# A change to a kernel

A Trainium2 kernel in raw Bass. Each change is traced through the code before it is run; then its result is given, and at the end why.

## The inputs

From the reference program:

~~~python
D_MODEL = 1024
BATCH = 1
SEQ = 256
DEPTH = 4
N_MIXERS = 3
FOX_HEADS = 16
FOX_HEAD_DIM = D_MODEL // FOX_HEADS
Q_BLOCK = 128
S5_GROUP = 16
S5_GROUPS = D_MODEL // S5_GROUP
S5_STATE = 64
SCAN_CHUNK = 128
POOL_WINDOWS = (2, 4, 8, 16)
POOL_GROUP = D_MODEL // len(POOL_WINDOWS)
D_FF = ((8 * D_MODEL + 3 * 256 - 1) // (3 * 256)) * 256
DN_ALPHA = (2.0 * DEPTH) ** 0.25
DN_BETA = (8.0 * DEPTH) ** -0.25
LN_EPS = 1e-5
N_FOX = (DEPTH + 2) // 3
N_S5 = (DEPTH + 1) // 3
N_POOL = DEPTH // 3
kernel_name = "fox_s5_pool_interleaved_deepnorm"
_drawn_inputs = setup_inputs
def setup_inputs(seed: int = 0) -> dict:
    key = jax.random.key(seed)
    ks = jax.random.split(key, 32)
    f32 = jnp.float32
    def nrm(k, shape, sc):
        return jax.random.normal(k, shape, f32) * sc
    d = D_MODEL
    a_im_base = math.pi * jnp.arange(S5_STATE, dtype=f32)
    return {
        "x": nrm(ks[0], (BATCH, SEQ, d), 1.0),
        "ln_g": 1.0 + nrm(ks[1], (DEPTH, 2, d), 0.02),
        "ln_b": nrm(ks[2], (DEPTH, 2, d), 0.02),
        "fox_w_qkv": nrm(ks[3], (N_FOX, d, 3 * d), d ** -0.5),
        "fox_w_f": nrm(ks[4], (N_FOX, d, FOX_HEADS), 0.1 * d ** -0.5),
        "fox_b_f": jax.random.uniform(ks[5], (N_FOX, FOX_HEADS), f32, 1.0, 6.0),
        "fox_w_o": nrm(ks[6], (N_FOX, d, d), DN_BETA * d ** -0.5),
        "s5_w_in": nrm(ks[7], (N_S5, d, d), d ** -0.5),
        "s5_a_re": -0.5 + nrm(ks[8], (N_S5, S5_GROUPS, S5_STATE), 0.01),
        "s5_a_im": a_im_base + nrm(ks[9], (N_S5, S5_GROUPS, S5_STATE), 0.01),
        "s5_log_dt": jax.random.uniform(ks[10], (N_S5, S5_GROUPS), f32, math.log(1e-3), math.log(1e-1)),
        "s5_b_re": nrm(ks[11], (N_S5, S5_GROUPS, S5_STATE, S5_GROUP), (2 * S5_GROUP) ** -0.5),
        "s5_b_im": nrm(ks[12], (N_S5, S5_GROUPS, S5_STATE, S5_GROUP), (2 * S5_GROUP) ** -0.5),
        "s5_c_re": nrm(ks[13], (N_S5, S5_GROUPS, S5_GROUP, S5_STATE), S5_STATE ** -0.5),
        "s5_c_im": nrm(ks[14], (N_S5, S5_GROUPS, S5_GROUP, S5_STATE), S5_STATE ** -0.5),
        "s5_d": nrm(ks[15], (N_S5, d), 1.0),
        "s5_w_glu": nrm(ks[16], (N_S5, d, 2 * d), DN_BETA * d ** -0.5),
        "s5_b_glu": nrm(ks[17], (N_S5, 2 * d), 0.02),
        "pool_w_in": nrm(ks[18], (N_POOL, d, d), d ** -0.5),
        "pool_w_grp": nrm(ks[19], (N_POOL, len(POOL_WINDOWS), POOL_GROUP, POOL_GROUP), POOL_GROUP ** -0.5),
        "pool_scale": 1.0 + nrm(ks[20], (N_POOL, d), 0.02),
        "pool_w_out": nrm(ks[21], (N_POOL, d, d), DN_BETA * d ** -0.5),
        "ffn_w1": nrm(ks[22], (DEPTH, d, D_FF), d ** -0.5),
        "ffn_w3": nrm(ks[23], (DEPTH, d, D_FF), d ** -0.5),
        "ffn_w2": nrm(ks[24], (DEPTH, D_FF, d), DN_BETA * D_FF ** -0.5),
    }
def setup_inputs(seed=0):
    import zlib
    import numpy as np
    out = dict(_drawn_inputs(seed))
    spreads = {}
    factors = {'fox_w_f': 37.087,
     's5_a_re': 64.0,
     's5_a_im': 64.0,
     's5_log_dt': 64.0,
     's5_b_re': 64.0,
     's5_b_im': 64.0,
     's5_c_re': 64.0,
     's5_c_im': 64.0,
     's5_b_glu': 28.294,
     'pool_scale': 76.324}
    for name, (base, spread) in spreads.items():
        noise = np.random.default_rng([zlib.crc32(name.encode()), seed]).standard_normal(out[name].shape)
        drawn = base * np.exp(spread * noise) if base else spread * noise
        out[name] = __import__('jax').numpy.asarray(drawn.astype(out[name].dtype))
    for name, factor in factors.items():
        out[name] = (out[name] * factor).astype(out[name].dtype)
    return out
~~~

## The kernel

This version passes the check below. Parts that the changes do not touch are left out, as marked.

~~~python
from contextlib import ExitStack
import numpy as np
import concourse.bass as bass
from concourse import mybir
F32 = mybir.dt.float32
F32R = mybir.dt.float32r
I32 = mybir.dt.int32
ALU = mybir.AluOpType
ACT = mybir.ActivationFunctionType
AX_X = mybir.AxisListType.X
P = 128
SEQ = 256
D = 1024
KC = D // P
TM = SEQ // P
HALF = 512
DEPTH = 4
D_FF = 2816
FCH = D_FF // P
HEADS, HD = 16, 64
PAIRS = HEADS // 2
GROUPS, GC, ST = 64, 16, 64
# ... lines 23 to 25 left out
ALPHA = (2.0 * DEPTH) ** 0.25
# ... lines 27 to 29 left out
SPL = 3
T_FOX = KC + 2 * PAIRS + KC
T_S5 = KC + 2 * KC
T_POOL = KC + 2 + KC
T_FFN = 3 * FCH
MIXERS = ("fox", "s5", "pool", "fox")
MIX_TILES = {"fox": T_FOX, "s5": T_S5, "pool": T_POOL}
# ... lines 37 to 48 left out
TWO_PI = (6.28125, 0.0019350051879882812, 3.019916e-07)
MAGIC = 12582912.0
# ... lines 51 to 65 left out
def build(nc, t, layers=DEPTH, last_ffn=True):
# ... lines 67 to 72 left out
    n_ln = 2 * layers
    with ExitStack() as ctx:
        def sb(name, shape, dt=F32):
            return ctx.enter_context(nc.sbuf_tensor(name, shape, dt))
        def sem(name):
            return ctx.enter_context(nc.semaphore(name))
        bank = [ctx.enter_context(nc.psum_tensor(f"bank{i}", [P, HALF], F32)) for i in range(8)]
        cst = sb("cst", [P, C_N])
        raw = sb("raw", [P, RAW, D])
        whi = sb("whi", [P, SPL, D], F32R)
        wlo = sb("wlo", [P, SPL, D], F32R)
        x_tm = sb("x_tm", [P, TM, D])
        xhi = sb("xhi", [P, KC, SEQ], F32R)
        xlo = sb("xlo", [P, KC, SEQ], F32R)
        silu = sb("silu", [P, SEQ])
        hval = sb("hval", [P, SEQ])
        hhi = sb("hhi", [P, 2, SEQ], F32R)
        hlo = sb("hlo", [P, 2, SEQ], F32R)
        ln_col = sb("ln_col", [P, 2, 2 * DEPTH, KC])
        stats = sb("stats", [P, TM, 2, 6])
# ... lines 93 to 98 stand in the diff
        bf = sb("bf", [HEADS, 2])
# ... lines 100 to 108 left out
        ohi, olo = overlay(("ohi", [P, KC, SEQ], F32R), ("olo", [P, KC, SEQ], F32R))
        cosT, sinT = overlay(("cosT", [P, GROUPS, NBLK], F32), ("sinT", [P, GROUPS, NBLK], F32))
        sb("held", [P, 2 * KC * SEQ])
        qa, ka, vt, sc, pT, zg, ones = overlay(
            ("qa", [KQ, HEADS, SEQ], F32), ("ka", [KQ, HEADS, SEQ], F32), ("vt", [P, TM, D], F32),
            ("sc", [P, 2, 3 * P], F32), ("pT", [P, 2, 3 * P], F32), ("zg", [HEADS, 4, SEQ], F32), ("ones", [HEADS, SEQ], F32))
# ... lines 115 to 118 left out
        res = slot[0][:, :].rearrange("p (m d) -> p m d", m=TM)
        xval = slot[4][:, :].rearrange("p (b c) -> p b c", b=4)
        gb = slot[2][:, :].rearrange("p (k d) -> p k d", k=2)
        raw_landed = [sem(f"raw_landed{i}") for i in range(RAW)]
        w_hi, w_lo, w_used = sem("w_hi"), sem("w_lo"), sem("w_used")
# ... lines 124 to 131 stand in the diff
        dve_own, act_own, pool_own = sem("dve_own"), sem("act_own"), sem("pool_own")
        stored = sem("stored")
        gate_ps, gate_z, gate_l, ka_rows, qa_rows = sem("gate_ps"), sem("gate_z"), sem("gate_l"), sem("ka_rows"), sem("qa_rows")
        v_sb, q_sb, k_sb = sem("v_sb"), sem("q_sb"), sem("k_sb")
        s_ps, s_sb, e_sb, p_sb = sem("s_ps"), sem("s_sb"), sem("e_sb"), sem("p_sb")
        pT_ps, pT_sb, o_ps, ohi_sb, olo_sb = sem("pT_ps"), sem("pT_sb"), sem("o_ps"), sem("ohi_sb"), sem("olo_sb")
        prm_act, prm_dve = sem("prm_act"), sem("prm_dve")
# ... lines 139 to 146 left out
        glu_ps, sig_sb, glu_sb = sem("glu_ps"), sem("sig_sb"), sem("glu_sb")
# ... lines 148 to 190 left out
        def _(pool):
# ... lines 192 to 199 left out
            def step(ins):
                own[0] += 1
                ins.then_inc(pool_own, 1)
                pool.wait_ge(pool_own, own[0])
# ... lines 204 to 214 left out
                def r(i, n=1):
                    return slot[0][:, i * G:(i + n) * G]
# ... lines 217 to 282 left out
            for l in range(layers):
# ... lines 284 to 293 left out
                for k in range(2):
# ... lines 295 to 298 left out
                    for q in range(2):
                        pool.dma_start(gb[:, q, :], t["ln_row"][q, n].partition_broadcast(P)).then_inc(gb_landed, 16)
                    if n == 1 and layers > 1:
                        s5_tables()
                    pool.wait_ge(gb_landed, 32 * (n + 1))
# ... lines 304 to 310 stand in the diff
        @block.scalar
        def _(act):
            nxt = [0]
            own = [0]
            def step(ins):
                own[0] += 1
                ins.then_inc(act_own, 1)
                act.wait_ge(act_own, own[0])
            def hi(c, k=0):
                act.wait_ge(raw_landed[c % RAW], 16 * (c // RAW + 1) + 16 * k)
                if c >= SPL:
                    act.wait_ge(w_used, c - SPL + 1 + RAW * k)
                nc.scalar.activation(whi[:, c % SPL, :], raw[:, c % RAW, :], ACT.Copy).then_inc(w_hi, 1)
            def hi_to(c):
# ... lines 325 to 340 stand in the diff
                E0 = FCH * l
# ... lines 342 to 357 left out
                act.wait_ge(w_used, T0 + 3 * c)
                nc.scalar.activation(silu[:, :], bank[4][:, 0:SEQ], ACT.Silu).then_inc(silu_ready, 1)
# ... lines 360 to 366 stand in the diff
                act.wait_ge(gate_z, f + 1)
                step(nc.scalar.activation(zg[:, 2, :], zg[:, 1, :], ACT.Exp, scale=-1.0))
# ... lines 369 to 374 stand in the diff
                E1 = PAIRS * f
                E2 = HEADS * f
                for j in range(PAIRS + 2):
# ... lines 378 to 391 left out
                    if 1 <= j <= PAIRS:
                        for s in range(2):
# ... lines 394 to 396 left out
                            nc.scalar.activation(sc[:, s, P:3 * P], sc[:, s, P:3 * P], ACT.Exp, scale=0.125,
                                                 bias=smx[:, s, 3:4], accum_out=smx[:, s, 5:6]).then_inc(e_sb, 1)
# ... lines 399 to 405 stand in the diff
                for c in range(KC):
                    hi_to(T0 + c + 2)
                    act.wait_ge(wb_ps, 2 * c + 1)
                    nc.scalar.copy(BT[:, 8 * c:8 * c + 4, :], bank[4 + (2 * c) % 4][:, :].rearrange("p (g n) -> p g n", g=4)).then_inc(bt_sb, 1)
# ... lines 410 to 447 left out
                for b in range(4):
                    act.wait_ge(yT_ps, b + 1)
# ... lines 450 to 456 stand in the diff
                        else:
                            act.wait_ge(w_used, T0 + KC + (j + 1) * KC)
                        nc.scalar.activation(slot[1][:, (2 * j + m) * HALF:(2 * j + m + 1) * HALF], bank[4 * j + 2 * m + 1][:, :], ACT.Sigmoid).then_inc(sig_sb, 1)
            def poolmix(l):
                T0 = starts[l]
                act.wait_ge(later_landed, 16 * len(LATER))
                act.wait_ge(pads_zero, 1)
                for c in range(KC):
                    hi_to(T0 + c + 2)
                    act.wait_ge(w_used, T0 + c + 1)
# ... lines 467 to 474 left out
                for c in range(2):
                    hi_to(T0 + KC + c + 2)
                    for e in range(4):
                        q = 4 * c + e
                        if e < 3:
                            act.wait_ge(pg_ps, 3 * c + e + 1)
# ... lines 481 to 494 stand in the diff
                kind = MIXERS[l]
# ... lines 496 to 498 left out
                elif kind == "s5":
# ... lines 500 to 512 stand in the diff
            own = [0]
            V = nc.vector
            def step(ins):
                own[0] += 1
                ins.then_inc(dve_own, 1)
                dve.wait_ge(dve_own, own[0])
            def lo(c, k=0):
                dve.wait_ge(w_hi, c + 1 + RAW * k)
                V.tensor_tensor(wlo[:, c % SPL, :], raw[:, c % RAW, :], whi[:, c % SPL, :].bitcast(F32), ALU.subtract).then_inc(w_lo, 1)
            def lo_to(c):
# ... lines 523 to 576 stand in the diff
                def gate(c, k=0):
                    dve.wait_ge(silu_ready, E0 + c + 1 + 2 * k)
                    dve.wait_ge(w_used, T0 + 3 * c + (1 if c else 2) + RAW * k)
# ... lines 580 to 595 left out
                chunk(FCH - 2)
# ... lines 597 to 603 stand in the diff
                lo_to(T0 + 2)
                dve.wait_ge(gate_ps, f + 1)
                step(V.tensor_scalar(zg[:, 0, :], bank[7][0:HEADS, 0:SEQ], bf[:, f:f + 1], None, ALU.add))
                step(V.tensor_scalar(zg[:, 3, :], zg[:, 0, :], -1.0, None, ALU.mult))
                V.tensor_tensor(zg[:, 1, :], zg[:, 0, :], zg[:, 3, :], ALU.max).then_inc(gate_z, 1)
                step(V.tensor_scalar(zg[:, 3, :], zg[:, 3, :], 0.0, 8.0, ALU.max, ALU.mult))
                step(V.memset(ones[:, :], 1.0))
                dve.wait_ge(gate_l, f + 1)
                step(V.scalar_tensor_tensor(zg[:, 1, :], zg[:, 2, :], 8.0, zg[:, 3, :], ALU.mult, ALU.add))
                step(V.tensor_tensor_scan(zg[:, 0, :], ones[:, :], zg[:, 1, :], 0.0, ALU.mult, ALU.add))
# ... lines 614 to 619 stand in the diff
                for j in range(PAIRS + 2):
# ... lines 621 to 643 left out
                            V.tensor_scalar(smx[:, s, 2:4], smx[:, s, 0:2], -0.125, None, ALU.mult).then_inc(s_sb, 1)
# ... lines 645 to 651 stand in the diff
                step(V.tensor_scalar(a, a, MAGIC, None, ALU.subtract))
                step(V.tensor_scalar(a, a, -127.0, 128.0, ALU.max, ALU.min))
                step(V.scalar_tensor_tensor(b, a, -LN2_HI, x, ALU.mult, ALU.add))
                step(V.scalar_tensor_tensor(b, a, -LN2_LO, b, ALU.mult, ALU.add))
                step(V.tensor_scalar(ci.bitcast(I32), a, 127.0, float(1 << 23), ALU.add, ALU.mult))
                step(V.tensor_scalar(y, b, EXP_C[0], None, ALU.mult))
                for cf in EXP_C[1:] + [1.0]:
                    step(V.scalar_tensor_tensor(y, y, cf, b, ALU.add, ALU.mult))
                step(V.tensor_scalar(y, y, 1.0, None, ALU.add))
                step(V.tensor_tensor(y, y, ci, ALU.mult))
            def cmul(yr, yi, ar, ai, br, bi, t1, t2):
                step(V.tensor_tensor(t1, ar, br, ALU.mult))
                step(V.tensor_tensor(t2, ai, bi, ALU.mult))
                step(V.tensor_tensor(yr, t1, t2, ALU.subtract))
# ... lines 666 to 693 stand in the diff
                    lo_to(T0 + c + 2)
                    dve.wait_ge(wb_ps, 2 * c + 2)
                    V.tensor_copy(BT[:, 8 * c + 4:8 * c + 8, :], bank[5 + (2 * c) % 4][:, :].rearrange("p (g n) -> p g n", g=4)).then_inc(bt_sb2, 1)
                dve.wait_ge(x_ready, TM * 2 * l)
# ... lines 698 to 700 left out
                def r(i):
                    return slot[4][:, i * G:(i + 1) * G]
# ... lines 703 to 745 left out
                for j in range(4):
# ... lines 747 to 750 left out
                    V.tensor_tensor(Hs[:, q, 1:NBLK], rot[:, q, 0:NBLK - 1], tmp0[:, q, 0:NBLK - 1], ALU.add).then_inc(hs_sb, 1)
                dve.wait_ge(y_ps, 4)
                step(V.memset(ones_row, 1.0))
                for b in range(4):
# ... lines 755 to 768 stand in the diff
# ... lines 769 to 794 left out
                V.tensor_tensor(olo[:, c - 1, :], slot[3][:, ((c - 1) % 2) * SEQ:((c - 1) % 2 + 1) * SEQ], ohi[:, c - 1, :].bitcast(F32), ALU.subtract).then_inc(plo_sb, 1)
                for c in range(2):
                    lo_to(T0 + KC + c + 2)
                    for e in range(4):
# ... lines 799 to 836 stand in the diff
                    ins = mm(dst, wl, bhi[:, kc, :], start=False, stop=(i == len(chunks) - 1))
                return ins
            def tm(c, a_hi, a_lo, banks, first, last, done=None):
                s = c % SPL
                for m in range(TM):
                    cols = slice(m * P, (m + 1) * P)
                    for j in range(2):
                        mm(banks[2 * m + j][:, :], a_hi[:, cols], whi[:, s, j * HALF:(j + 1) * HALF], start=first, stop=False)
                    for j in range(2):
                        mm(banks[2 * m + j][:, :], a_hi[:, cols], wlo[:, s, j * HALF:(j + 1) * HALF], start=False, stop=False)
                    for j in range(2):
                        ins = mm(banks[2 * m + j][:, :], a_lo[:, cols], whi[:, s, j * HALF:(j + 1) * HALF], start=False, stop=last)
# ... lines 849 to 870 stand in the diff
                acc = bank[0:4]
                def up(c, k=0, first=False):
                    t0 = T0 + (3 * c - 1 if not first else 0)
# ... lines 874 to 893 stand in the diff
                down(0, first=True)
                up(2)
                down(1)
                with pe.Fori(0, (FCH - 4) // 2) as k:
                    up(3, k)
                    down(2, k)
# ... lines 900 to 916 stand in the diff
                    tq = T0 + KC + 2 * j
                    if j < PAIRS:
                        pe.wait_ge(w_lo, tq + 1)
# ... lines 920 to 950 left out
                    if j >= 2:
# ... lines 952 to 954 left out
                        for s in range(2):
# ... lines 956 to 959 left out
                            ins = mm(o[dst, P:SEQ], vt[:, 1, h * HD:(h + 1) * HD], pT[:, s, SEQ:3 * P], start=False, stop=True)
# ... lines 961 to 976 stand in the diff
                            pe.wait_ge((bt_sb, bt_sb2)[i], c - 1)
                        for g in range(4):
                            ins = nc.tensor.transpose(bank[4 + (2 * c + i) % 4][:, g * P:(g + 1) * P], BT[:, 8 * c + 4 * i + g, :], ident)
                        ins.then_inc(wb_ps, 1)
# ... lines 981 to 1034 left out
                T1 = T0 + KC
                pe.wait_ge(ylo_sb, 4)
                pe.wait_ge(bglu_landed, 16)
                for j in range(2):
                    banks = bank[4 * j:4 * j + 4]
                    for m in range(TM):
                        for v in range(2):
                            mm(banks[2 * m + v][:, :], ones_row, bglu[:, v * D + j * HALF:v * D + (j + 1) * HALF], start=True, stop=False)
                    for c in range(KC):
                        pe.wait_ge(w_lo, T1 + j * KC + c + 1)
                        def done(m, ins):
                            if m == 0:
                                ins.then_inc(glu_ps, 1)
                        ins = tm(T1 + j * KC + c, ohi[:, c, :], olo[:, c, :], banks, False, c == KC - 1, done if c == KC - 1 else None)
# ... lines 1049 to 1060 stand in the diff
                    pe.wait_ge(w_lo, T1 + c + 1)
                    for gl in range(2):
                        gi = 2 * c + gl
                        pe.wait_ge(plo_sb, 2 * gi + 2)
                        for e in range(2):
# ... lines 1066 to 1072 left out
                            else:
# ... lines 1074 to 1083 stand in the diff
            n = 0
# ... lines 1085 to 1101 left out
    def fm(a, c):
        tiles.append(a[:, c * P:(c + 1) * P].reshape(KC, P, P).transpose(1, 0, 2).reshape(P, D))
    def tm(a, kc):
        tiles.append(a[kc * P:(kc + 1) * P, :])
    seen = {"fox": 0, "s5": 0, "pool": 0}
    for l, kind in enumerate(MIXERS):
# ... lines 1108 to 1149 left out
    are, aim, ldt = w["s5_a_re"][0], w["s5_a_im"][0], w["s5_log_dt"][0]
    br, bi = w["s5_b_re"][0], w["s5_b_im"][0]
    cr, ci = (w[k][0].transpose(0, 2, 1) for k in ("s5_c_re", "s5_c_im"))
    ldt = np.broadcast_to(ldt[:, None], are.shape)
# ... lines 1154 to 1181 left out
~~~

## The check

Each version is built for the chip and then run in the instruction-level simulator with its race detector on. The run must end, and the outputs must be finite and agree with the reference within bounds. A version can fail by a data race, a semaphore race, a deadlock, NaN or inf, wrong values, a read of memory that it has not written, or a refusal by the build. The simulator fills memory that was never written with NaN and refuses most reads of bytes that still belong to an earlier tile.

## Change 1, to the kernel above

~~~diff
--- before.py
+++ after.py
@@ -93,6 +93,7 @@
         mv = sb("mv", [P, TM, 2])
         std = sb("std", [P, TM, 1])
         rstd = sb("rstd", [P, TM, 1])
+        nmr = sb("nmr", [P, 1])
         slot = [sb(f"slot{i}", [P, 2 * D]) for i in range(5)]
         smx = sb("smx", [P, 2, 8])
         wf = sb("wf", [P, 2, KC, HEADS])
@@ -124,8 +125,10 @@
         small_landed = sem("small_landed")
         later_landed, x_landed, bglu_landed = sem("later_landed"), sem("x_landed"), sem("bglu_landed")
         sub_done = sem("sub_done")
-        var_ready, std_ready, xn_ready = sem("var_ready"), sem("std_ready"), sem("xn_ready")
-        xnT_ready, xval_ready, xhi_ready, xT_ready = sem("xnT_ready"), sem("xval_ready"), sem("xhi_ready"), sem("xT_ready")
+        var_ready, std_ready, rstd_ready = sem("var_ready"), sem("std_ready"), sem("rstd_ready")
+        xn_ready = [sem("xn0_ready"), sem("xn1_ready")]
+        xval_ready = [sem("xval_dve"), sem("xval_act")]
+        xnT_ready, xhi_ready, xT_ready = sem("xnT_ready"), sem("xhi_ready"), sem("xT_ready")
         gb_landed, x_ready = sem("gb_landed"), sem("x_ready")
         silu_ready = sem("silu_ready")
         h_ready, hhi_ready, hlo_ready = sem("h_ready"), sem("hhi_ready"), sem("hlo_ready")
@@ -304,7 +307,7 @@
                     if n == n_ln - 1:
                         break
                     for m in range(TM):
-                        pool.wait_ge(xn_ready, TM * n + m + 1)
+                        pool.wait_ge(xn_ready[m], n + 1)
                         step(TT(x_tm[:, m, :], res[:, m, :], gb[:, 0, :], ALU.mult))
                         TT(x_tm[:, m, :], x_tm[:, m, :], gb[:, 1, :], ALU.add).then_inc(x_ready, 1)
                     n += 1
@@ -325,16 +328,31 @@
                 while nxt[0] <= min(c, n_tiles - 1):
                     hi(nxt[0])
                     nxt[0] += 1
-            def ln(n, nexttile):
+            def ln(n, ahead):
                 if n >= 0:
                     nc.scalar.preload_act_table(ACT.Sqrt)
                     for m in range(TM):
                         act.wait_ge(var_ready, TM * n + m + 1)
                         nc.scalar.activation(std[:, m, :], mv[:, m, 1:2], ACT.Sqrt, bias=cst[:, C_EPS:C_EPS + 1]).then_inc(std_ready, 1)
+                        if m == 0 and n < n_ln - 1:
+                            act.wait_ge(rstd_ready, n + 1)
+                            nc.scalar.activation(res[:, 0, :], res[:, 0, :], ACT.Identity, scale=rstd[:, 0, :], bias=nmr[:, :]).then_inc(xn_ready[0], 1)
                     if n == n_ln - 1:
                         return
+                hi_to(ahead)
                 for b in range(4):
-                    act.wait_ge(xval_ready, 4 * (n + 1) + b + 1)
+                    if b % 2:
+                        act.wait_ge(xnT_ready, 4 * (n + 1) + b + 1)
+                        for q in range(2):
+                            cols = slice(q * SEQ, (q + 1) * SEQ)
+                            k = 2 * b + q
+                            if n < 0:
+                                ins = nc.scalar.copy(xval[:, b, cols], bank[4 + b][:, cols])
+                            else:
+                                ins = nc.scalar.activation(xval[:, b, cols], bank[4 + b][:, cols], ACT.Identity,
+                                                           scale=ln_col[:, 0, n, k:k + 1], bias=ln_col[:, 1, n, k:k + 1])
+                        ins.then_inc(xval_ready[1], 1)
+                    act.wait_ge(xval_ready[b % 2], 2 * (n + 1) + b // 2 + 1)
                     nc.scalar.activation(xhi[:, 2 * b:2 * b + 2, :], xval[:, b, :].rearrange("p (k t) -> p k t", k=2), ACT.Copy).then_inc(xhi_ready, 1)
             def ffn(l):
                 T0 = starts[l] + MIX_TILES[MIXERS[l]]
@@ -360,7 +378,7 @@
                 act.wait_ge(h_ready, E0 + c + 1)
                 nc.scalar.activation(hhi[:, c % 2, :], hval[:, :], ACT.Copy).then_inc(hhi_ready, 1)
                 nxt[0] = T0 + T_FFN - 1
-                hi_to(T0 + T_FFN + 1)
+                hi_to(T0 + T_FFN)
             def fox(l, f):
                 T0 = starts[l]
                 hi_to(T0 + 2)
@@ -369,6 +387,9 @@
                 nc.scalar.activation(zg[:, 2, :], zg[:, 2, :], ACT.Ln, bias=1.0).then_inc(gate_l, 1)
                 for c in range(KC):
                     hi_to(T0 + c + 2)
+                if l == 0 and layers > 1:
+                    act.wait_ge(prm_dve, 1)
+                    nc.scalar.activation(slot[0][:, 6 * GROUPS:8 * GROUPS], slot[0][:, 4 * GROUPS:6 * GROUPS], ACT.Sin).then_inc(prm_act, 1)
                 for j in range(2):
                     act.wait_ge(w_used, T0 + KC)
                     nc.scalar.copy(vt[:, 0, j * HALF:(j + 1) * HALF], bank[j][:, :]).then_inc(v_sb, 1)
@@ -399,7 +420,7 @@
                     if j >= 2:
                         act.wait_ge(o_ps, E1 + j - 1)
                         nc.scalar.copy(ohi[:, j - 2, :], bank[2 + j % 2][:, 0:SEQ]).then_inc(ohi_sb, 1)
-                for c in range(KC):
+                for c in range(KC - 1):
                     hi_to(T0 + KC + 2 * PAIRS + c + 2)
             def s5(l):
                 T0 = starts[l]
@@ -450,7 +471,7 @@
                     nc.scalar.copy(ohi[:, 2 * b:2 * b + 2, :], bank[4 + b][:, :].rearrange("p (k t) -> p k t", k=2)).then_inc(yhi_sb, 1)
                 for j in range(2):
                     for c in range(KC):
-                        hi_to(T0 + KC + j * KC + c + 2)
+                        hi_to(min(T0 + KC + j * KC + c + 2, T0 + T_S5))
                     for m in range(TM):
                         if m == 0:
                             act.wait_ge(glu_ps, j + 1)
@@ -481,14 +502,10 @@
                         else:
                             act.wait_ge(w_used, T0 + KC + c + 1)
                         nc.scalar.activation(xhi[:, q, :], bank[4 + q % 4][:, 0:SEQ], ACT.Copy, scale=pscale[:, q:q + 1]).then_inc(zhi_sb, 1)
-                for c in range(KC):
+                for c in range(KC - 1):
                     hi_to(T0 + KC + 2 + c + 2)
             act.wait_ge(small_landed, 16 * len(FIRST))
-            if layers > 1:
-                act.wait_ge(prm_dve, 1)
-                nc.scalar.activation(slot[0][:, 6 * GROUPS:8 * GROUPS], slot[0][:, 4 * GROUPS:6 * GROUPS], ACT.Sin).then_inc(prm_act, 1)
-            hi_to(1)
-            ln(-1, 0)
+            ln(-1, 2)
             n = 0
             f = 0
             for l in range(layers):
@@ -500,13 +517,15 @@
                     s5(l)
                 else:
                     poolmix(l)
-                ln(n, 0)
+                end = starts[l] + MIX_TILES[kind]
+                ln(n, end + 1)
                 ffn(l)
-                ln(n + 1, 0)
+                ln(n + 1, end + T_FFN + 2)
                 n += 2
-            act.wait_ge(x_ready, 2 * (n_ln - 1) + TM)
-            act.dma_start(t["out"].rearrange("(m p) d -> p m d", m=TM), x_tm[:, :, :]).then_inc(stored, 16)
-            act.wait_ge(stored, 16)
+            for m in range(TM):
+                act.wait_ge(x_ready, TM * (n_ln - 1) + m + 1)
+                act.dma_start(t["out"][m * P:(m + 1) * P, :], x_tm[:, m, :]).then_inc(stored, 16)
+            act.wait_ge(stored, 16 * TM)
         @block.vector
         def _(dve):
             nxt = [0]
@@ -523,54 +542,67 @@
                 while nxt[0] <= min(c, n_tiles - 1):
                     lo(nxt[0])
                     nxt[0] += 1
-            def ln(n, last_tile=None, src=None):
+            def residual(n, m, j, src):
+                if n > 0 and j == 0:
+                    dve.wait_ge(x_ready, TM * (n - 1) + m + 1)
+                cols = slice(j * HALF, (j + 1) * HALF)
+                step(V.scalar_tensor_tensor(res[:, m, cols], x_tm[:, m, cols], ALPHA, src, ALU.mult, ALU.add))
+                return V.bn_stats(stats[:, m, j, :], res[:, m, cols])
+            def mean_rstd(n, m):
+                dve.wait_ge(std_ready, TM * n + m + 1)
+                step(V.reciprocal(rstd[:, m, :], std[:, m, :]))
+            def ln(n, ahead, last_tile=None, glu=None):
                 if n >= 0:
-                    in_psum = src is None
-                    if in_psum:
-                        src = lambda m, j: bank[2 * m + j][:, :]
                     if n == 0 and layers > 1:
                         dve.wait_ge(lam_ready, 1)
                     for m in range(TM):
-                        if n > 0:
-                            dve.wait_ge(x_ready, TM * (n - 1) + m + 1)
-                        if n == 0:
-                            dve.wait_ge(x_landed, 16)
-                        if in_psum and m == 0:
-                            dve.wait_ge(sub_done, n + (1 if n < 2 else 0))
-                        if in_psum and m == 1:
-                            dve.wait_ge(w_used, last_tile + 1)
                         for j in range(2):
-                            cols = slice(j * HALF, (j + 1) * HALF)
-                            step(V.scalar_tensor_tensor(res[:, m, cols], x_tm[:, m, cols], ALPHA, src(m, j), ALU.mult, ALU.add))
-                            ins = V.bn_stats(stats[:, m, j, :], res[:, m, cols])
+                            if glu is None:
+                                b = 2 * m + j
+                                if b < 3:
+                                    dve.wait_ge(sub_done, 3 * (n - (1 if n > 2 else 0)) + b + 1)
+                                else:
+                                    dve.wait_ge(w_used, last_tile + 1)
+                                ins = residual(n, m, j, bank[b][:, :])
+                            elif j == 1:
+                                ins = residual(n, m, j, glu(m, j))
+                            if m == 1 and j == 0 and n < n_ln - 1:
+                                mean_rstd(n, 0)
+                                V.tensor_scalar(nmr[:, :], mv[:, 0, 0:1], rstd[:, 0, :], -1.0, ALU.mult, ALU.mult).then_inc(rstd_ready, 1)
                         step(ins)
                         V.bn_aggr(mv[:, m, :], stats[:, m, :, :]).then_inc(var_ready, 1)
-                    for m in range(TM):
-                        dve.wait_ge(std_ready, TM * n + m + 1)
-                        step(V.reciprocal(rstd[:, m, :], std[:, m, :]))
-                        V.tensor_scalar(res[:, m, :], res[:, m, :], mv[:, m, 0:1], rstd[:, m, :], ALU.subtract, ALU.mult).then_inc(xn_ready, 1)
                     if n == n_ln - 1:
                         dve.wait_ge(gb_landed, 32 * n_ln)
                         for m in range(TM):
-                            dve.wait_ge(xn_ready, TM * n + m + 1)
-                            step(V.tensor_tensor(x_tm[:, m, :], res[:, m, :], gb[:, 0, :], ALU.mult))
-                            V.tensor_tensor(x_tm[:, m, :], x_tm[:, m, :], gb[:, 1, :], ALU.add).then_inc(x_ready, 1)
+                            dve.wait_ge(var_ready, TM * n + m + 1)
+                            step(V.scalar_tensor_tensor(x_tm[:, m, :], res[:, m, :], mv[:, m, 0:1], gb[:, 0, :], ALU.subtract, ALU.mult))
+                            mean_rstd(n, m)
+                            V.scalar_tensor_tensor(x_tm[:, m, :], x_tm[:, m, :], rstd[:, m, :], gb[:, 1, :], ALU.mult, ALU.add).then_inc(x_ready, 1)
                         return
+                    mean_rstd(n, 1)
+                    V.tensor_scalar(res[:, 1, :], res[:, 1, :], mv[:, 1, 0:1], rstd[:, 1, :], ALU.subtract, ALU.mult).then_inc(xn_ready[1], 1)
+                lo_to(ahead)
                 if n == 1 and layers > 1:
                     dve.wait_ge(tables, 1)
-                for b in range(4):
+                def x_lo(b):
+                    dve.wait_ge(xval_ready[b % 2], 2 * (n + 1) + b // 2 + 1)
+                    dve.wait_ge(xhi_ready, 4 * (n + 1) + b + 1)
+                    V.tensor_tensor(xlo[:, 2 * b:2 * b + 2, :], xval[:, b, :].rearrange("p (k t) -> p k t", k=2),
+                                    xhi[:, 2 * b:2 * b + 2, :].bitcast(F32), ALU.subtract).then_inc(xT_ready, 1)
+                for b in (0, 2):
                     dve.wait_ge(xnT_ready, 4 * (n + 1) + b + 1)
                     if n < 0:
-                        V.tensor_copy(xval[:, b, :], bank[4 + b][:, :]).then_inc(xval_ready, 1)
+                        V.tensor_copy(xval[:, b, :], bank[4 + b][:, :]).then_inc(xval_ready[0], 1)
                     else:
                         for q in range(2):
                             cols = slice(q * SEQ, (q + 1) * SEQ)
                             ins = V.tensor_scalar(xval[:, b, cols], bank[4 + b][:, cols], ln_col[:, 0, n, 2 * b + q:2 * b + q + 1],
                                                   ln_col[:, 1, n, 2 * b + q:2 * b + q + 1], ALU.mult, ALU.add)
-                        ins.then_inc(xval_ready, 1)
-                    dve.wait_ge(xhi_ready, 4 * (n + 1) + b + 1)
-                    V.tensor_tensor(xlo[:, 2 * b:2 * b + 2, :], xval[:, b, :].rearrange("p (k t) -> p k t", k=2),
-                                    xhi[:, 2 * b:2 * b + 2, :].bitcast(F32), ALU.subtract).then_inc(xT_ready, 1)
+                        ins.then_inc(xval_ready[0], 1)
+                    if b == 0:
+                        x_lo(0)
+                for b in (1, 2, 3):
+                    x_lo(b)
             def ffn(l):
                 T0 = starts[l] + MIX_TILES[MIXERS[l]]
                 E0 = FCH * l
@@ -597,7 +629,7 @@
                 gate(FCH - 1)
                 gate_lo(FCH - 1)
                 nxt[0] = T0 + T_FFN - 1
-                lo_to(T0 + T_FFN + 1)
+                lo_to(T0 + T_FFN)
             def fox(l, f):
                 T0 = starts[l]
                 E1, E2 = PAIRS * f, HEADS * f
@@ -614,6 +646,8 @@
                 V.tensor_copy(ka[HD:KQ, :, :], zg[:, 0, :].unsqueeze(1).to_broadcast([HEADS, HEADS, SEQ])).then_inc(ka_rows, 1)
                 for c in range(KC):
                     lo_to(T0 + c + 2)
+                    if l == 0 and layers > 1:
+                        s5_angles(c)
                 dve.wait_ge(w_used, T0 + KC)
                 for j in range(2):
                     V.tensor_copy(vt[:, 1, j * HALF:(j + 1) * HALF], bank[2 + j][:, :]).then_inc(v_sb, 1)
@@ -645,7 +679,7 @@
                     if j >= 2:
                         dve.wait_ge(ohi_sb, E1 + j - 1)
                         V.tensor_tensor(olo[:, j - 2, :], bank[2 + j % 2][:, 0:SEQ], ohi[:, j - 2, :].bitcast(F32), ALU.subtract).then_inc(olo_sb, 1)
-                for c in range(KC):
+                for c in range(KC - 1):
                     lo_to(T0 + KC + 2 * PAIRS + c + 2)
             def vexp(y, x, a, b, ci):
                 step(V.tensor_scalar(a, x, 1.4426950408889634, MAGIC, ALU.mult, ALU.add))
@@ -666,28 +700,34 @@
                 step(V.tensor_tensor(t1, ar, bi, ALU.mult))
                 step(V.tensor_tensor(t2, ai, br, ALU.mult))
                 step(V.tensor_tensor(yi, t1, t2, ALU.add))
-            def s5_angles():
+            def s5_angles(part):
                 def r(i, n=1):
                     return slot[0][:, i * GROUPS:(i + n) * GROUPS]
                 ar, ai, ldt = prm[:, 0, :], prm[:, 1, :], prm[:, 2, :]
                 dt, th, den, t1, mag, t2 = r(0), r(1), r(2), r(3), r(8), r(10)
-                vexp(dt, ldt, t1, t2, r(9))
-                step(V.tensor_tensor(th, ai, dt, ALU.mult))
-                step(V.tensor_tensor(r(11), ar, dt, ALU.mult))
-                vexp(mag, r(11), t1, t2, r(9))
-                step(V.tensor_scalar(t1, th, 1.0 / (2 * np.pi), MAGIC, ALU.mult, ALU.add))
-                step(V.tensor_scalar(t1, t1, MAGIC, None, ALU.subtract))
-                for cpart in TWO_PI:
-                    step(V.scalar_tensor_tensor(th, t1, -cpart, th, ALU.mult, ALU.add))
-                step(V.tensor_scalar(r(4), th, np.pi, -np.pi, ALU.min, ALU.max))
-                step(V.tensor_scalar(t1, r(4), np.pi / 2, -2 * np.pi, ALU.is_gt, ALU.mult))
-                step(V.scalar_tensor_tensor(t2, r(4), np.pi / 2, t1, ALU.add, ALU.add))
-                step(V.tensor_scalar(r(5), t2, np.pi, -np.pi, ALU.min, ALU.max))
-                step(V.tensor_tensor(t1, ar, ar, ALU.mult))
-                step(V.tensor_tensor(t2, ai, ai, ALU.mult))
-                step(V.tensor_tensor(t1, t1, t2, ALU.add))
-                V.reciprocal(den, t1).then_inc(prm_dve, 1)
-            def s5(l):
+                if part == 0:
+                    vexp(dt, ldt, t1, t2, r(9))
+                if part == 1:
+                    step(V.tensor_tensor(th, ai, dt, ALU.mult))
+                    step(V.tensor_tensor(r(11), ar, dt, ALU.mult))
+                if part == 2:
+                    vexp(mag, r(11), t1, t2, r(9))
+                if part == 3:
+                    step(V.tensor_scalar(t1, th, 1.0 / (2 * np.pi), MAGIC, ALU.mult, ALU.add))
+                    step(V.tensor_scalar(t1, t1, MAGIC, None, ALU.subtract))
+                    for cpart in TWO_PI:
+                        step(V.scalar_tensor_tensor(th, t1, -cpart, th, ALU.mult, ALU.add))
+                    step(V.tensor_scalar(r(4), th, np.pi, -np.pi, ALU.min, ALU.max))
+                if part == 4:
+                    step(V.tensor_scalar(t1, r(4), np.pi / 2, -2 * np.pi, ALU.is_gt, ALU.mult))
+                    step(V.scalar_tensor_tensor(t2, r(4), np.pi / 2, t1, ALU.add, ALU.add))
+                    step(V.tensor_scalar(r(5), t2, np.pi, -np.pi, ALU.min, ALU.max))
+                if part == 5:
+                    step(V.tensor_tensor(t1, ar, ar, ALU.mult))
+                    step(V.tensor_tensor(t2, ai, ai, ALU.mult))
+                    step(V.tensor_tensor(t1, t1, t2, ALU.add))
+                    V.reciprocal(den, t1).then_inc(prm_dve, 1)
+            def s5(l, n):
                 T0 = starts[l]
                 G = GROUPS
                 for c in range(KC):
@@ -755,14 +795,18 @@
                     dve.wait_ge(yhi_sb, b + 1)
                     V.tensor_tensor(olo[:, 2 * b:2 * b + 2, :], bank[4 + b][:, :].rearrange("p (k t) -> p k t", k=2),
                                     ohi[:, 2 * b:2 * b + 2, :].bitcast(F32), ALU.subtract).then_inc(ylo_sb, 1)
+                def glu(m, j):
+                    dve.wait_ge(sig_sb, 2 * j + m + 1)
+                    q = slice((2 * j + m) * HALF, (2 * j + m + 1) * HALF)
+                    step(V.tensor_tensor(slot[3][:, q], bank[4 * j + 2 * m][:, :], slot[1][:, q], ALU.mult))
+                    return slot[3][:, q]
                 for j in range(2):
                     for c in range(KC):
-                        lo_to(T0 + KC + j * KC + c + 2)
+                        lo_to(min(T0 + KC + j * KC + c + 2, T0 + T_S5))
                     for m in range(TM):
-                        dve.wait_ge(sig_sb, 2 * j + m + 1)
-                        q = slice((2 * j + m) * HALF, (2 * j + m + 1) * HALF)
-                        ins = V.tensor_tensor(slot[3][:, q], bank[4 * j + 2 * m][:, :], slot[1][:, q], ALU.mult)
-                        step(ins)
+                        if j == 0:
+                            residual(n, m, 0, glu(m, 0))
+                return glu
             def poolmix(l):
                 T0 = starts[l]
                 V.memset(slot[1][:, 0:6 * 272], 0.0).then_inc(pads_zero, 1)
@@ -799,38 +843,39 @@
                         q = 4 * c + e
                         dve.wait_ge(zhi_sb, q + 1)
                         V.scalar_tensor_tensor(xlo[:, q, :], bank[4 + q % 4][:, 0:SEQ], pscale[:, q:q + 1], xhi[:, q, :].bitcast(F32), ALU.mult, ALU.subtract).then_inc(zlo_sb, 1)
-                for c in range(KC):
+                for c in range(KC - 1):
                     lo_to(T0 + KC + 2 + c + 2)
             dve.wait_ge(small_landed, 16 * len(FIRST))
-            if layers > 1:
-                s5_angles()
-            lo_to(1)
-            ln(-1)
+            ln(-1, 2)
             n = 0
             f = 0
             for l in range(layers):
                 kind = MIXERS[l]
-                src = None
+                glu = None
                 if kind == "fox":
                     fox(l, f)
                     f += 1
                 elif kind == "s5":
-                    s5(l)
-                    src = lambda m, j: slot[3][:, (2 * j + m) * HALF:(2 * j + m + 1) * HALF]
+                    glu = s5(l, n)
                 else:
                     poolmix(l)
-                ln(n, starts[l] + MIX_TILES[kind] - 1, src)
+                end = starts[l] + MIX_TILES[kind]
+                ln(n, end + 1, end - 1, glu)
                 ffn(l)
-                ln(n + 1, starts[l] + MIX_TILES[kind] + T_FFN - 1)
+                ln(n + 1, end + T_FFN + 2, end + T_FFN - 1)
                 n += 2
         @block.tensor
         def _(pe):
             mm = nc.tensor.matmul
-            def fm(c, k, dst, bhi, blo, chunks=None, w_at=None, last=True):
+            def x_split(n, kc):
+                if n is not None and kc % 2 == 0:
+                    pe.wait_ge(xT_ready, 4 * (n + 1) + kc // 2 + 1)
+            def fm(c, k, dst, bhi, blo, chunks=None, w_at=None, n=None):
                 chunks = list(range(KC)) if chunks is None else chunks
                 w_at = (lambda i: slice(i * P, (i + 1) * P)) if w_at is None else w_at
                 s = c % SPL
                 for i, kc in enumerate(chunks):
+                    x_split(n, kc)
                     wh, wl = whi[:, s, w_at(i)], wlo[:, s, w_at(i)]
                     mm(dst, wh, bhi[:, kc, :], start=(i == 0), stop=False)
                     mm(dst, wh, blo[:, kc, :], start=False, stop=False)
@@ -849,22 +894,33 @@
                     if done is not None:
                         done(m, ins)
                 return ins
+            def tm_end(acts, ready):
+                ready(0)
+                for i, b in ((0, 0), (0, 1), (1, 0), (1, 1), (0, 2), (1, 2), (0, 3), (1, 3)):
+                    if (i, b) == (1, 0):
+                        ready(1)
+                    c, a_hi, a_lo = acts[i]
+                    m, s = b // 2, c % SPL
+                    cols, half = slice(m * P, (m + 1) * P), slice(b % 2 * HALF, (b % 2 + 1) * HALF)
+                    mm(bank[b][:, :], a_hi[:, cols], whi[:, s, half], start=False, stop=False)
+                    mm(bank[b][:, :], a_hi[:, cols], wlo[:, s, half], start=False, stop=False)
+                    ins = mm(bank[b][:, :], a_lo[:, cols], whi[:, s, half], start=False, stop=(i == 1))
+                    if b == 3:
+                        used(ins)
+                    elif i == 1:
+                        ins.then_inc(sub_done, 1)
             def used(ins):
                 ins.then_inc(w_used, 1)
             def lnT(n, src):
-                for b in range(4):
-                    for q in range(2):
-                        for m in range(TM):
-                            if b == 0 and q == 0 and n >= 0:
-                                pe.wait_ge(xn_ready, TM * n + m + 1)
+                for m in range(TM):
+                    if n >= 0:
+                        pe.wait_ge(xn_ready[m], n + 1)
+                    for b in range(4):
+                        for q in range(2):
                             ins = nc.tensor.transpose(bank[4 + b][:, q * SEQ + m * P:q * SEQ + (m + 1) * P],
                                                       src[:, m, (2 * b + q) * P:(2 * b + q + 1) * P], ident)
-                    ins.then_inc(xnT_ready, 1)
-            def sub(n):
-                def done(m, ins):
-                    if m == 0:
-                        ins.then_inc(sub_done, 1)
-                return done
+                        if m == TM - 1:
+                            ins.then_inc(xnT_ready, 1)
             def ffn(l, n):
                 T0 = starts[l] + MIX_TILES[MIXERS[l]]
                 E0 = FCH * l
@@ -874,20 +930,18 @@
                     pe.wait_ge(w_lo, t0 + 1 + RAW * k)
                     if E0 + c >= 1:
                         pe.wait_ge(silu_ready, E0 + c + 2 * k)
-                    if first:
-                        pe.wait_ge(xT_ready, 4 * (n + 1))
-                    ins = fm(t0, k, bank[4][:, 0:SEQ], xhi, xlo)
+                    ins = fm(t0, k, bank[4][:, 0:SEQ], xhi, xlo, n=n if first else None)
                     used(ins)
                     pe.wait_ge(w_lo, t0 + 2 + RAW * k)
                     if E0 + c >= 1:
                         pe.wait_ge(h_ready, E0 + c + 2 * k)
                     ins = fm(t0 + 1, k, bank[5][:, 0:SEQ], xhi, xlo)
                     used(ins)
-                def down(c, k=0, t=None, first=False, last=False):
-                    t = T0 + 3 * c + 4 if t is None else t
+                def down(c, k=0, first=False):
+                    t = T0 + 3 * c + 4
                     pe.wait_ge(w_lo, t + 1 + RAW * k)
                     pe.wait_ge(hlo_ready, E0 + c + 1 + 2 * k)
-                    ins = tm(t, hhi[:, c % 2, :], hlo[:, c % 2, :], acc, first, last, sub(n) if last else None)
+                    ins = tm(t, hhi[:, c % 2, :], hlo[:, c % 2, :], acc, first, False)
                     used(ins)
                 up(0, first=True)
                 up(1)
@@ -900,17 +954,23 @@
                     up(4, k)
                     down(3, k)
                 up(FCH - 1)
-                down(FCH - 2)
-                down(FCH - 1, t=T0 + T_FFN - 1, last=True)
+                t, h = T0 + T_FFN - 2, FCH - 2
+                def ready(i):
+                    pe.wait_ge(w_lo, t + i + 1)
+                    pe.wait_ge(hlo_ready, E0 + h + i + 1)
+                tm_end([(t + i, hhi[:, (h + i) % 2, :], hlo[:, (h + i) % 2, :]) for i in range(2)], ready)
             def fox(l, f, n):
                 T0 = starts[l]
                 E1, E2 = PAIRS * f, HEADS * f
-                pe.wait_ge(xT_ready, 4 * (n + 1) )
                 for kc in range(KC):
+                    b = kc // 2
+                    if kc % 2 == 0:
+                        pe.wait_ge(xval_ready[b % 2], 2 * (n + 1) + b // 2 + 1)
                     ins = mm(bank[7][0:HEADS, 0:SEQ], wf[:, f, kc, :], xval[:, kc // 2, (kc % 2) * SEQ:(kc % 2 + 1) * SEQ], start=(kc == 0), stop=(kc == KC - 1))
                 ins.then_inc(gate_ps, 1)
                 for c in range(KC):
                     pe.wait_ge(w_lo, T0 + c + 1)
+                    x_split(n, c)
                     ins = tm(T0 + c, xhi[:, c, :], xlo[:, c, :], bank[0:4], c == 0, c == KC - 1)
                     used(ins)
                 for j in range(PAIRS + 2):
@@ -961,16 +1021,17 @@
                         ins.then_inc(o_ps, 1)
                 T1 = T0 + KC + 2 * PAIRS
                 pe.wait_ge(olo_sb, E1 + PAIRS)
-                for c in range(KC):
+                for c in range(KC - 2):
                     pe.wait_ge(w_lo, T1 + c + 1)
-                    ins = tm(T1 + c, ohi[:, c, :], olo[:, c, :], bank[0:4], c == 0, c == KC - 1, sub(n) if c == KC - 1 else None)
-                    used(ins)
+                    used(tm(T1 + c, ohi[:, c, :], olo[:, c, :], bank[0:4], c == 0, False))
+                tm_end([(T1 + c, ohi[:, c, :], olo[:, c, :]) for c in (KC - 2, KC - 1)],
+                       lambda i: pe.wait_ge(w_lo, T1 + KC - 2 + i + 1))
             def s5(l, n):
                 T0 = starts[l]
-                pe.wait_ge(xT_ready, 4 * (n + 1))
                 pe.wait_ge(tables, 1)
                 for c in range(KC):
                     pe.wait_ge(w_lo, T0 + c + 1)
+                    x_split(n, c)
                     used(tm(T0 + c, xhi[:, c, :], xlo[:, c, :], bank[0:4], c == 0, c == KC - 1))
                     for i in range(2):
                         if c >= 2:
@@ -1049,12 +1110,11 @@
                         used(ins)
             def poolmix(l, n):
                 T0 = starts[l]
-                pe.wait_ge(xT_ready, 4 * (n + 1))
                 for c in range(KC):
                     pe.wait_ge(w_lo, T0 + c + 1)
                     if c >= 2:
                         pe.wait_ge(pu_sb, c - 1)
-                    ins = fm(T0 + c, 0, bank[c % 2][:, 0:SEQ], xhi, xlo)
+                    ins = fm(T0 + c, 0, bank[c % 2][:, 0:SEQ], xhi, xlo, n=n if c == 0 else None)
                     used(ins)
                 T1 = T0 + KC
                 for c in range(2):
@@ -1074,10 +1134,11 @@
                                 ins.then_inc(pg_ps, 1)
                 T2 = T1 + 2
                 pe.wait_ge(zlo_sb, KC)
-                for c in range(KC):
+                for c in range(KC - 2):
                     pe.wait_ge(w_lo, T2 + c + 1)
-                    ins = tm(T2 + c, xhi[:, c, :], xlo[:, c, :], bank[0:4], c == 0, c == KC - 1, sub(n) if c == KC - 1 else None)
-                    used(ins)
+                    used(tm(T2 + c, xhi[:, c, :], xlo[:, c, :], bank[0:4], c == 0, False))
+                tm_end([(T2 + c, xhi[:, c, :], xlo[:, c, :]) for c in (KC - 2, KC - 1)],
+                       lambda i: pe.wait_ge(w_lo, T2 + KC - 2 + i + 1))
             pe.wait_ge(small_landed, 16 * len(FIRST))
             pe.wait_ge(x_landed, 16)
             lnT(-1, x_tm)
~~~

### Trace

1. The diff, hunk by hunk.
- New SBUF tile `nmr` [P, 1].
- Semaphores: `rstd_ready` is new. `xn_ready` splits by m. `xval_ready` splits into a DVE and an ACT semaphore.
- Pool: waits `xn_ready[m]` at n+1 before reading `res[:, m]`.
- ACT `ln`: normalises `res[:, 0]`, calls `hi_to(ahead)`, and evacuates banks 5 and 7 (odd b) itself.
- ACT ffn/fox/s5/pool: shorter `hi_to` tails. The Sin activation moves into the first fox. The output is stored per m.
- DVE: `residual`, `mean_rstd`, a new `ln` with `glu`, and `s5_angles(part)` spread over the first fox.
- PE: `x_split`, `tm_end`, `lnT` with m outermost, and the whole-x waits `xT_ready, 4 * (n + 1)` replaced by waits per block in fox, s5, pool and ffn.

2. Semaphore counts of `tm_end`. Its order is (0,0),(0,1),(1,0),(1,1),(0,2),(1,2),(0,3),(1,3). `sub_done` rises at (1,0),(1,1),(1,2), so 3 per call. `used` fires at (0,3) and (1,3), in tile order. s5 (n = 2) does not call it. DVE waits `3 * (n - (1 if n > 2 else 0)) + b + 1`: n = 0 gives 1..3, n = 1 gives 4..6, n = 3 gives 7..9. These agree. Bank 3 waits for `last_tile + 1` on `w_used`, which (1,3) supplies. The accumulation flags also hold: start is False, and stop is set on i = 1 only.

3. Can `hi_to(ahead)` lock up? After a mixer ending at `end`, ACT does hi(end+1), which needs `w_used` at end-1. After ffn with E = end + T_FFN, hi(E+2) needs E. PE reaches both without x of the next stage. In the ffn tail, hi(E) needs E-2, while (0,3) of tile E-2 gives E-1. The counts close.

4. The moved `s5_angles`. Parts 0..5 run on DVE at c = 0..5 of the first fox, between calls of `lo_to(T0 + c + 2)`. ACT runs hi up to T0+9 before it waits for `prm_dve`. hi(9) needs `w_used` 7, so tile 6, and its `lo` comes at c = 4. No part waits on ACT, so no cycle is visible. `slot[0]` aliases `res`, whose first write (n = 0) follows `dve.wait_ge(lam_ready, 1)`. The Pool lines that produce `lam_ready` are left out.

5. The removed `dve.wait_ge(x_landed, 16)`. PE waits `x_landed`, transposes, and increments `xnT_ready`. DVE waits that in `ln(-1, 2)` long before reading `x_tm` at n = 0. The order is transitive and holds.

6. The handshake over xval at n = -1. DVE evacuates b = 0 from bank 4 and increments `xval_ready[0]` to 1. ACT at b = 0 waits for that and writes `xhi`. At b = 1 ACT waits `xnT_ready` 2 and copies bank 5, then increments `xval_ready[1]`. DVE does `x_lo(0)`, then b = 2 from bank 6, and ACT handles b = 3 from bank 7. Nothing deadlocks. ACT's read of bank 7 is its last evacuation, after the `xhi` writes of b = 0, 1 and 2.

7. Who writes banks 4..7 next? In the fox layer the old code had `pe.wait_ge(xT_ready, 4 * (n + 1) )`, at n = -1 the value the old `ln(-1)` had to match in its hidden call. That line is gone. The new loop is `pe.wait_ge(xval_ready[b % 2], 2 * (n + 1) + b // 2 + 1)` for even kc, followed by `mm(bank[7][0:HEADS, 0:SEQ], wf[:, f, kc, :], xval...)`.
For the first fox, taking the call that pairs with `ln(-1, 2)` as n = -1, kc = 0 has b = 0 and waits only for `xval_ready[0]` >= 1. The matmul with `start=True` then overwrites bank 7, partitions 0..15, columns 0..255.
Bank 7 at that moment holds the transposes of b = 3: `bank[4 + b][:, q * SEQ + m * P:...]` with b = 3. Its reader is `nc.scalar.copy(xval[:, b, cols], bank[4 + b][:, cols])` at b = 3, q = 0, columns 0..255.

8. Does anything order ACT's read before that matmul? The PE wait on `xval_ready[1]` at 2 (b = 3) comes only at kc = 6, after six matmuls into bank 7. The kc = 0 wait is met by DVE's copy of bank 4. ACT has not even passed b = 0 there, because it waits for the same increment. On the printed lines PE is free to write bank 7 while ACT is still at b = 0..2. The Trainium skill's PSUM page says any two engines must be semaphore-guarded per bank × quadrant, and that a collision gives wrong data. The destination bytes themselves overlap (partitions 0..15, columns 0..255), so this is a plain write-against-read race, and in practice the write comes first. Tokens of chunk 6 on partitions 0..15 would then also be corrupted.

9. Could the hidden lines 1085 to 1101 restore the order? They are left out, so the calls themselves are unseen. The printed `lnT` ends without a wait for evacuation, and the printed `fox` opens directly with the loop. The diff leaves those hidden lines unchanged, and the removed wait inside `fox` was the printed guard of that bank.

10. s5, the same pattern. `x_split(n, c)` at c = 0 waits for b = 0 only, then the first transposes go to `bank[4 + (2 * c + i) % 4]`, so bank 4 and bank 5. Bank 5 still belongs to ACT's b = 1 evacuation, and no wait on `xval_ready[1]` or on a later xT count stands before i = 1. That is a second unordered pair.

11. `lnT` after s5 (n = 2). DVE's order is glu(0,1), then at m = 1, j = 0 `rstd_ready`, then glu(1,1), which reads bank 4*1 + 2*1 = 6. After `rstd_ready` ACT normalises `res[:, 0]` and increments `xn_ready[0]`. PE then transposes m = 0 into banks 4..7, bank 6 included. Nothing makes PE wait for glu(1,1), so this is a third race, though a likely late one.

12. ffn's first `up`: the first `fm` waits for all four blocks before it finishes, and bank 4 was evacuated at b = 0. Bank 5 is written only afterwards, so it holds. The pool mixer writes banks 0 and 1, whose residual reads precede `xn_ready[1]`.

13. New operands. ACT's Identity takes scale and bias as [P, 1] SBUF pointers, and `nmr` and `rstd` are written before `rstd_ready`. DVE's `scalar_tensor_tensor` in the last norm works in place on identical ranges, with `step` between the dependent operations. No illegal operand shows.

14. Weighing. The bank 7 overwrite in the first fox is met first and arises on essentially every schedule. The s5 and glu pairs follow later. Wrong values would come with it, but a race detector should report the unordered PE write and ACT read of bank 7 first. The forecast is a data race in PSUM.

Verdict before the run: it fails with a data race (chance of passing: 4 in 100).

### Result

The version deadlocked.

~~~text
DeadlockException: Deadlock detected!
simulate(): machine quiescent with 57 timeline(s) still parked — deadlock:
  core 0 I-159: parked on SemWait { wait: SyncWait { sync_type: semaphore, id: 151, ant_name: Some("prm_act"), wait_mode: sem_ge_imm, wait_value: Some(1), wait_reg: None }, receive_overhead_ns: 35 }
  core 0 I-1752: parked on SemWait { wait: SyncWait { sync_type: semaphore, id: 134, ant_name: Some("gate_ps"), wait_mode: sem_ge_imm, wait_value: Some(1), wait_reg: None }, receive_overhead_ns: 7 }
[cut]
~~~

## Trying a fix

I-1752 waits for `gate_ps` 1, a DVE wait, so `ln(-1, 2)` has ended and each `xval_ready` stands at 2. I-159's `prm_act` is a consequence: ACT sits before Sin. The message is cut before PE's line. The old `4 * (n + 1)` had to mean 4 in the first fox, so n is likely 0 there, not step 7's -1. The new fox line then asks 2 * 1 + 0 + 1 = 3, one block too many; `x_split` likewise asks 5 of 4. Bases must be `2 * n` and `4 * n`, mended where PE counts, leaving the calls alone. Lower counts expose steps 7, 10 and 11: bank 7 needs all odd evacuations first, the s5 transposes need their own bank's evacuation, and `glu(1, 1)` must precede `rstd_ready`.

~~~diff
--- before.py
+++ after.py
@@ -566,5 +566,7 @@
                                 ins = residual(n, m, j, bank[b][:, :])
                             elif j == 1:
-                                ins = residual(n, m, j, glu(m, j))
+                                ins = residual(n, m, j, src)
+                            else:
+                                src = glu(m, 1)
                             if m == 1 and j == 0 and n < n_ln - 1:
                                 mean_rstd(n, 0)
@@ -870,5 +872,5 @@
             def x_split(n, kc):
                 if n is not None and kc % 2 == 0:
-                    pe.wait_ge(xT_ready, 4 * (n + 1) + kc // 2 + 1)
+                    pe.wait_ge(xT_ready, 4 * n + kc // 2 + 1)
             def fm(c, k, dst, bhi, blo, chunks=None, w_at=None, n=None):
                 chunks = list(range(KC)) if chunks is None else chunks
@@ -963,8 +965,9 @@
                 T0 = starts[l]
                 E1, E2 = PAIRS * f, HEADS * f
+                pe.wait_ge(xval_ready[1], 2 * (n + 1))
                 for kc in range(KC):
                     b = kc // 2
                     if kc % 2 == 0:
-                        pe.wait_ge(xval_ready[b % 2], 2 * (n + 1) + b // 2 + 1)
+                        pe.wait_ge(xval_ready[b % 2], 2 * n + b // 2 + 1)
                     ins = mm(bank[7][0:HEADS, 0:SEQ], wf[:, f, kc, :], xval[:, kc // 2, (kc % 2) * SEQ:(kc % 2 + 1) * SEQ], start=(kc == 0), stop=(kc == KC - 1))
                 ins.then_inc(gate_ps, 1)
@@ -1037,4 +1040,6 @@
                         if c >= 2:
                             pe.wait_ge((bt_sb, bt_sb2)[i], c - 1)
+                        else:
+                            pe.wait_ge(xval_ready[i], 2 * n + c + 1)
                         for g in range(4):
                             ins = nc.tensor.transpose(bank[4 + (2 * c + i) % 4][:, g * P:(g + 1) * P], BT[:, 8 * c + 4 * i + g, :], ident)
~~~

Every block wait now ends at a count the preceding norm supplies: 2 per `xval_ready`, 4 for `xT_ready`. The added waits depend only on ACT and DVE evacuations, which need nothing further from PE, so no cycle should arise. Bank 7, the s5 banks and bank 6 are ordered before reuse. The main risk is a later fault in the left-out lines, such as `slot[0]` reuse in s5 or around the moved Sin. A pass is more likely than not. Chance of passing: 75 in 100.

The patched version passed the check.

The run confirms the lower counts and finds no fault in the whole patch; the patched version was not run on a chip, and no hunk was tested alone. The try inferred n = 0 across left-out calls, which the pass bears out. The patch cures the fault. It gives up overlap: the gate matmuls start only after both odd evacuations, and `rstd_ready` follows `glu(1, 1)`. No further printed place needs mending.

## Why change 1 failed

The rule: when a whole-stage wait is split by block, each target must be one that can have come by then, and here, with the increments of `xT_ready` unchanged, its last target must be the old total. It comes from the code's own counts. Before the change, one wait for `4 * (n + 1)` met that total and also kept PE off banks 4 to 7 until they were read. A chip would hang too; the Trainium skill's page on debugging hangs names unsatisfiable semaphore waits.

The trace in hindsight. Step 7 went wrong: it took "the call that pairs with `ln(-1, 2)` as n = -1". The printed PE line `n = 0` and the removed `pe.wait_ge(xT_ready, 4 * (n + 1) )` contradict this, since n = -1 makes the old wait 0 and guards nothing.

Step 8's "the kc = 0 wait is met by DVE's copy of bank 4" is thus false, and its race is not reached; step 14's "arises on essentially every schedule" falls with it. Step 4's walk left out `dve.wait_ge(gate_ps, f + 1)`, which precedes part 0 and carries PE's stop on to `prm_dve`. Step 10 fails likewise: s5 at n = 2 would wait for 13 where 12 can have come. Step 12 misses it too: the first `fm` of ffn waits through the same `x_split`, so its wait for the four blocks could not be met.

The bank hazards of steps 7 and 10 arise only once the counts are lowered: as printed, PE's waits ask for more than the norms before them supply, so PE never reaches those writes. The hazard of step 11 does not rest on these counts and stands in the failing text behind the hang. The patched version orders all three, but no run showed any of them as a race.

To carry over. When a wait for a whole stage's total is split into waits per block on the same semaphore and its increments are unchanged, check that the last block's target equals the old total, and in any split compare the first target with the increments that can have come by then, using the printed start value of the index.
